# A change to a kernel

A Trainium2 kernel in raw Bass. Each change is traced through the code before it is run; then its result is given, and at the end why.

## The inputs

From the reference program:

~~~python
D_MODEL = 1024
BATCH = 1
SEQ = 256
DEPTH = 2
GRID_W = 64
CTX_LEN = 256
CONV_WIDTH = 3
D_CONV = 512
N_DIFF_HEADS = 4
DIFF_QK_DIM = 64
DIFF_V_DIM = 128
D_ATTN = N_DIFF_HEADS * DIFF_V_DIM
N_FOURIER_GROUPS = 8
FOURIER_GROUP = D_MODEL // N_FOURIER_GROUPS
D_FF = 4 * D_MODEL
Q_BLOCK = 128
ROPE_BASE = 10000.0
LN_EPS = 1e-6
SUBLN_EPS = 1e-5
DEEPNORM_ALPHA = (2.0 * DEPTH) ** 0.25
DEEPNORM_BETA = (8.0 * DEPTH) ** -0.25
N_EVEN = (DEPTH + 1) // 2
N_ODD = DEPTH // 2
COL_CONV = 3 * D_CONV
COL_Q = N_DIFF_HEADS * 2 * DIFF_QK_DIM
COL_K = N_DIFF_HEADS * 2 * DIFF_QK_DIM
COL_V = D_ATTN
Q0 = COL_CONV
K0 = Q0 + COL_Q
V0 = K0 + COL_K
D_IN = V0 + COL_V
N_MIXERS = 2
N_LAYERS_A = (DEPTH + 1) // 2
N_LAYERS_B = DEPTH // 2
FOX_HEADS = 16
FOX_HEAD_DIM = D_MODEL // FOX_HEADS
FOX_IN = 4 * D_MODEL + FOX_HEADS
RET_HEADS = 4
RET_QK_DIM = D_MODEL // RET_HEADS
RET_V_DIM = 2 * D_MODEL // RET_HEADS
RET_CHUNK = 128
N_GROUPS = 4
EXPERTS_PER_GROUP = 8
TOP_K = 2
EPS = 1e-6
def setup_inputs(seed=0):
    out = dict(first_inputs(seed))
    for name, value in second_inputs(seed + 1).items():
        if name != "x":
            out[name + "_2"] = value
    return out
def setup_inputs(seed=0):
    import zlib
    import numpy as np
    out = dict(_drawn_inputs(seed))
    spreads = {}
    factors = {'ada_b': 3.352,
     'lambda_qk': 6.393,
     'subln_g': 8.0,
     'ret_gn_gain_2': 5.215,
     'norm_mix_2': 3.089,
     'router_group_b_2': 5.549,
     'router_expert_b_2': 7.617,
     'norm_final_2': 2.88}
    for name, (base, spread) in spreads.items():
        noise = np.random.default_rng([zlib.crc32(name.encode()), seed]).standard_normal(out[name].shape)
        drawn = base * np.exp(spread * noise) if base else spread * noise
        out[name] = __import__('jax').numpy.asarray(drawn.astype(out[name].dtype))
    for name, factor in factors.items():
        out[name] = (out[name] * factor).astype(out[name].dtype)
    return out
~~~

## The kernel

This version passes the check below. Parts that the changes do not touch are left out, as marked.

~~~python
import math
from contextlib import ExitStack
import numpy as np
import concourse.bass as bass
from concourse import mybir
P = 128
D = 1024
KT = D // P
SEQ = 256
TT = SEQ // P
GRID_W = 64
DEPTH = 2
# ... lines 13 to 15 left out
FF = 4 * D
FOX_HEADS = 16
FOX_DIM = D // FOX_HEADS
# ... lines 19 to 24 left out
WARM = 8
# ... lines 26 to 50 left out
VEC2 = {"ln_g": 0, "ln_b": 32, "mix": 64, "ffn": 80, "final": 96, "subln": 104, "conv": 105}
N_VEC2 = 117
ROW_ROUTER = 256
N_ROW = 256 + DEPTH * (GROUPS + E)
NR = GROUPS + E
ADA_PE = 2
ADA_HEAD = 6
# ... lines 58 to 66 stand in the diff
    if 1 <= _s <= N_DIFF:
# ... lines 68 to 82 stand in the diff
                   ("ret_out", 8), ("moe_norm_1", 1), ("router_1", 2), ("hn_1", 4), ("combine_1", 4),
                   ("final_norm", 1), ("final", 4)]):
    TILES[_name] = _at
    _at += _n
def build(nc, A, out):
    f32, f32r, i32, u32 = mybir.dt.float32, mybir.dt.float32r, mybir.dt.int32, mybir.dt.uint32
    ALU, ACT, AX = mybir.AluOpType, mybir.ActivationFunctionType, mybir.AxisListType
    ds = bass.ds
    with ExitStack() as ctx:
# ... lines 92 to 100 left out
        dense_w = sb("dense_w", [P, RING, 2, D])
# ... lines 102 to 108 left out
        cond = work[:, D:D + KT * 32].rearrange("p (k n) -> p k n", k=KT)
        ada_rows = work[:, 0:D].rearrange("p (q n) -> p q n", q=2)
# ... lines 111 to 117 left out
        ew = expert_w[:, :, :].rearrange("p s n -> p (s n)")
# ... lines 119 to 121 left out
        def part(t, at, *shape):
            n = int(np.prod(shape))
            v = t[:, at:at + n]
            if len(shape) == 2:
                return v.rearrange("p (a b) -> p a b", a=shape[0])
            if len(shape) == 3:
                return v.rearrange("p (a b c) -> p a b c", a=shape[0], b=shape[1])
            return v
        pieces = ew.rearrange("p (s a n) -> p s a n", s=PIECES, a=2)
        wk = work[:, :]
# ... lines 132 to 141 left out
        dft = part(wk, 8192, N_DFT)
        vrow1 = part(wk, 9728, P)
        vrow2 = part(wk, 9856, P)
        x_tok = part(ew, 0, TT, D)
        ctx_tok = part(ew, 16384, TT, D)
        uu = part(ew, 20480, KT, 2, SEQ)
        z_tok = part(ew, 18432, TT, D)
# ... lines 149 to 156 stand in the diff
        kall = part(ew, 14336, 4, 512)
        v_all = part(ew, 16384, 4, 512)
        cat = part(ew, 18432, KT, SEQ)
        pdT = part(ew, 20480, 2, 4, SEQ)
        expd = part(ew, 22528, 2, 2, 512)
        dft_mid = part(ew, 16384, KT, TT, 256)
        def parts(name, place, at, shape):
            t = nc.alloc_sbuf_tensor_at(name, [P] + shape, f32r, offset=start_of[place] + 4 * at)
            return t[tuple(slice(None) for _ in range(len(shape) + 1))]
        w_high = parts("w_high", "expert_w", 0, [RING, 2, D])
        w_high_in = parts("w_high_in", "expert_w", 12288, [2, 2, D])
        w_high_fox = parts("w_high_fox", "work", 0, [2, 2, D])
        w_high_ret = parts("w_high_ret", "expert_w", 16384, [2, 2, D])
        w_low = parts("w_low", "dense_w", 0, [RING, 2, D])
# ... lines 171 to 180 left out
        pairs = {"mlp": parts("u_pairs_mlp", "work", 4096, [KT, 2, SEQ]), "second": parts("u_pairs", "expert_w", 8192, [KT, 2, SEQ]),
                 "hidden": parts("hidden_pairs", "expert_w", 8192, [4 * KT, 2, SEQ])}
        LOW, HIGH = 0, 1
        hidden = part(ew, 8192, 4 * KT, 2, SEQ)
        fq = [part(ew, 12288, 8, SEQ), part(ew, 14336, 8, SEQ)]
        fk = [part(ew, 16384, 8, SEQ), part(ew, 18432, 8, SEQ)]
        PAD = [FOX_DIM, 0]
        fv = part(ew, 20480, TT, D)
        fgate = part(ew, 22528, KT, SEQ)
# ... lines 190 to 194 left out
        hn_tok = part(wk, 0, TT, D)
# ... lines 196 to 200 left out
        y_sb = part(wk, 5632, D)
# ... lines 202 to 209 left out
        out_tok = part(wk, 8704, TT, D)
# ... lines 211 to 217 left out
        rv = part(ew, 16384, TT, 2048)
        rqk = part(ew, 20480, 16, SEQ)
# ... lines 220 to 251 left out
        NORMS = ["post1_0", "mod2_0", "post2_0", "mod1_1", "post1_1", "mod2_1", "post2_1"]
# ... lines 253 to 260 left out
        def out_of(name, n):
            return S("normed"), KT * ALL_NORMS.index(name) + n
        PAIRED = ["mod2_0", "mod2_1", "fox_norm", "ret_norm"]
        def paired(part, name, n):
            return S(f"pair_{part}"), KT * PAIRED.index(name) + n
        def bank(t):
            return ps[t % BANKS]
# ... lines 268 to 270 left out
            eng.wait_ge(evacuated[t % BANKS], t // BANKS + 1)
        def open_bank(pe, t, i=0):
            if t >= BANKS:
                pe.wait_ge(evacuated[t % BANKS], t // BANKS + i)
        def evac(ins, t):
            return ins.then_inc(evacuated[t % BANKS], 1)
        WEIGHTS = [("ada", [A["ada_w"][0][:, r * D:(r + 1) * D] for r in range(ADA_PE)], ["ada_0", "ada_1"])]
# ... lines 278 to 284 stand in the diff
        WEIGHTS += [("fox_in", [A["fox_w_in_2"][0][:, i * D:(i + 1) * D] for i in range(4)], ["fox_q", "fox_k", "fox_v", "fox_g"]),
                    ("fox_out", [A["fox_w_out_2"][0]], ["fox_out"]),
                    ("ret_in", [A["ret_w_in_2"][0][:, i * D:(i + 1) * D] for i in range(6)],
                     ["ret_q", "ret_k", "ret_v0", "ret_v1", "ret_g0", "ret_g1"]),
                    ("ret_out", [A["ret_w_out_2"][0][i * D:(i + 1) * D, :] for i in range(2)], [None, "ret_out"])]
        TILES_OF = {"ada": 2, "fox_v": 4, "ret_v0": 4, "ret_v1": 4}
        CHUNKS, SOURCE, LAST_TILE, USED, SPLIT_NO = [], [], [], [], []
        for name, blocks, tiles in WEIGHTS:
            for i, w in enumerate(blocks):
                for j in range(RING):
                    CHUNKS.append((name, i, j))
                    SOURCE.append(w[j * 2 * P:(j + 1) * 2 * P, :])
                    t = None
                    if j == RING - 1 and tiles[i] is not None:
                        at, more = tiles[i] if isinstance(tiles[i], tuple) else (tiles[i], 0)
                        t = TILES[at] + more + TILES_OF.get(name if name == "ada" else at, 8) - 1
                    LAST_TILE.append(t)
                    USED.append(sum(x is None for x in LAST_TILE))
                    SPLIT_NO.append(sum(x[0] != "ada" for x in CHUNKS))
        HIGH_OF, WAS, holds = [], [], {}
        for at, (name, i, j) in enumerate(CHUNKS):
            where = {"w_in": (w_high_in if i < 2 and j >= 2 else w_high, j % 2), "fox_out": (w_high_fox, j % 2), "ret_out": (w_high_ret, (4 * i + j) % 2)}.get(
                name, (w_high, at % RING))
            key = (name if name in ("fox_out", "ret_out") else "in" if where[0] is w_high_in else "", where[1])
            HIGH_OF.append(where[0][:, where[1]])
            WAS.append(holds.get(key) if name != "ada" and at - holds.get(key, 0) < RING else None)
            if name != "ada":
                holds[key] = at
        def chunk(name, i, j):
            return CHUNKS.index((name, i, j))
        def ada_tiles(r):
# ... lines 316 to 321 stand in the diff
            else:
                wait_tile(sp, LAST_TILE[at])
        def wait_chunk(eng, at):
            eng.wait_ge(dense_in[at % RING], 16 * (at // RING + 1))
        def split_high(act, at, scale=1.0):
            wait_chunk(act, at)
            if WAS[at] is not None:
# ... lines 329 to 338 left out
        def w_scale(at):
            return {("fox_in", 0): FOX_DIM ** -0.5, ("ret_in", 1): (D // RET_HEADS) ** -0.5}.get(CHUNKS[at][:2])
        def load_ada(queue, q):
            r, k = 2 + q // KT, q % KT
            if q >= HALVES:
                queue.wait_ge(S("ada_used"), q - HALVES + 1)
            queue.dma_start(ada_w[q % HALVES], A["ada_w"][r // 6][k * P:(k + 1) * P, (r % 6) * D:(r % 6 + 1) * D]).then_inc(
                S(f"ada_in_{q % HALVES}"), 16)
        block = ctx.enter_context(nc.Block())
        @block.sync
        def _(sp):
# ... lines 350 to 353 left out
            def load_expert(l, pair, s):
                if s < KT:
                    src = A["expert_w_gu_2"][l, ds(2 * pair, 2), s * P:(s + 1) * P, :]
                else:
                    src = A["expert_w_down_2"][l, ds(2 * pair, 2), (s - KT) * P:(s - KT + 1) * P, :]
                sp.dma_start(pieces[:, s], src.rearrange("a p n -> p a n")).then_inc(expert_in[s], 16)
            sp.dma_start(const[:, 0:N_FIRST], A["consts"][:, 0:N_FIRST]).then_inc(S("in_const"), 16)
            sp.dma_start(x_tok, A["x"][0].rearrange("(t p) d -> p t d", p=P)).then_inc(S("in_x"), 16)
            for at in range(chunk("w_in", 1, 0)):
                load(at)
            sp.dma_start(ctx_tok, A["ctx"][0].rearrange("(t p) d -> p t d", p=P)).then_inc(S("in_ctx"), 16)
            sp.dma_start(const[:, N_FIRST:], A["consts"][:, N_FIRST:]).then_inc(S("in_const_rest"), 16)
            for at in range(chunk("w_in", 1, 0), chunk("w1_0", 1, 0)):
                load(at)
            for at in range(chunk("w1_0", 1, 0), chunk("w1_1", 0, 0)):
                load(at)
            wait_tile(sp, TILES["fold_a"] + 1)
            sp.dma_start(dft, A["dft"]).then_inc(S("in_dft"), 16)
            for at in range(chunk("w1_1", 0, 0), chunk("ret_in", 0, 0)):
# ... lines 373 to 376 left out
            for l in range(DEPTH):
# ... lines 378 to 387 left out
                if l == 0:
# ... lines 389 to 392 left out
                    sp.dma_start(decay, A["decay"].rearrange("p (a b) -> p a b", a=RET_HEADS)).then_inc(S("in_decay"), 16)
# ... lines 394 to 406 left out
        def _(pe):
            mm = nc.tensor.matmul
            ident = K("ident")
            def by_rows(name, i, tile, tiles, piece, ready=None, opens=True, closes=True):
                for j in range(RING):
                    at = chunk(name, i, j)
                    pe.wait_ge(S("w_split"), SPLIT_NO[at])
                    if ready is not None:
                        ready(j)
                    for n in range(tiles):
                        if opens and j == 0:
                            open_bank(pe, tile + n)
                        for kk in range(2):
                            last = piece(bank(tile + n), n, 2 * j + kk, HIGH_OF[at][:, kk], w_low[:, at % RING, kk],
                                         opens and 2 * j + kk == 0, closes and 2 * j + kk == KT - 1)
                        if closes and j == RING - 1:
                            last.then_inc(tile_ready, 1)
                    if LAST_TILE[at] is None:
                        last.then_inc(rows_used, 1)
            def columns(high, low):
                def piece(out, n, k, w, w_rest, start, stop):
                    c = slice(n * P, (n + 1) * P)
                    mm(out[:, 0:SEQ], w[:, c], high[:, k, :], start=start, stop=False)
                    mm(out[:, 0:SEQ], w_rest[:, c], high[:, k, :], start=False, stop=False)
                    return mm(out[:, 0:SEQ], w[:, c], low[:, k, :], start=False, stop=stop)
                return piece
            def tokens(high, low):
                def piece(out, n, k, w, w_rest, start, stop):
# ... lines 435 to 437 left out
                    return mm(out[:, :], low[:, k, rows], w[:, c], start=False, stop=stop)
                return piece
            def halves(where, k0=0):
                x = pairs[where][:, k0:k0 + KT]
                return x[:, :, HIGH, :], x[:, :, LOW, :]
            def pairs_of(name):
                def ready(j):
                    pe.wait_ge(*paired("high", name, 2 * j + 2))
                    pe.wait_ge(*paired("low", name, 2 * j + 2))
                return ready
# ... lines 448 to 453 left out
            def squares_ready(name):
                def ready(k):
                    if k % 2 == 0:
                        pe.wait_ge(S("squares"), 4 * ALL_NORMS.index(name) + k // 2 + 1)
                return ready
            def keep_warm(t, n):
                open_bank(pe, t)
                for _ in range(n):
                    mm(bank(t)[:, 0:SEQ], ident, K("rope_cos"), start=True, stop=True)
            def layer_norm(name, src, ready, then=None):
# ... lines 464 to 466 left out
                then() if then is not None else keep_warm(t + 2, WARM)
            def rms_norm(name):
                stat(TILES[name], K("mean_d"), squares, KT, squares_ready(name))
                keep_warm(TILES[name] + 1, WARM)
# ... lines 471 to 485 left out
            def fold_ada(t, *rotations):
                for x, r in enumerate(rotations):
                    pe.wait_ge(S("ada_used"), KT * (r - 1))
                    open_bank(pe, t + x)
                    for n in range(KT):
                        last = mm(bank(t + x)[:, n:n + 1], ada_sum[r][:, n * P:(n + 1) * P], K("ones")[:, 0:1], start=True, stop=True)
                    last.then_inc(tile_ready, 1)
# ... lines 493 to 526 left out
            def keys_and_values(out, n, k, w, w_rest, start, stop):
                if n < 4:
                    c = slice(n * P, (n + 1) * P)
                    high, low = (x[:, k].rearrange("p a n -> p (a n)") for x in (uu_high, uu_low))
                    mm(out[:, :], w[:, c], high, start=start, stop=False)
                    mm(out[:, :], w_rest[:, c], high, start=False, stop=False)
                    return mm(out[:, :], w[:, c], low, start=False, stop=stop)
                src, c = (n - 4) // 2, slice((n % 2) * P, (n % 2 + 1) * P)
                mm(out[:, :], uu_high[:, k, src, c], w[:, 512:D], start=start, stop=False)
                mm(out[:, :], uu_high[:, k, src, c], w_rest[:, 512:D], start=False, stop=False)
                return mm(out[:, :], uu_low[:, k, src, c], w[:, 512:D], start=False, stop=stop)
            of_x = columns(uu_high[:, :, 0], uu_low[:, :, 0])
            by_rows("w_in", 0, TILES["w_in"], 8, of_x, lambda j: pe.wait_ge(S("uu_low"), 2 * j + 2))
            pe.wait_ge(S("z_ready"), 2 * TT)
            turn("zc", ctx_tok)
            by_rows("w_in", 1, TILES["w_in_1"], 8, of_x)
# ... lines 543 to 553 left out
            by_rows("w_in", 2, TILES["w_kv"], 8, keys_and_values, lambda j: pe.wait_ge(S("uu_low"), KT + 2 * j + 2))
            for n in range(4):
                wait_evac(pe, TILES["w_kv"] + n)
            swapped("rope_k", lambda n: kraw[:, n, :])
            for n in range(4):
                wait_evac(pe, TILES["w_kv"] + 4 + n)
            T0 = TILES["attn"]
            pe.wait_ge(S("q_zero"), 2)
            keep_warm(T0 + diff_tile(0, 0), WARM)
            for step in range(N_DIFF + 2):
                if step < N_DIFF:
                    pe.wait_ge(S("rope_q_out"), step // 2 + 1)
                    pe.wait_ge(S("rope_k_out"), step // 2 + 1)
                    for qt in range(TT):
                        for c in range(2):
                            t = T0 + diff_tile(step, 2 * qt + c)
# ... lines 570 to 572 left out
                if 1 <= step <= N_DIFF:
                    g = step - 1
                    for qt in range(TT):
                        t = T0 + diff_tile(g, 4 + qt)
# ... lines 577 to 581 left out
                    t = T0 + diff_tile(g, 6)
                    for qt in range(TT):
                        wait_evac(pe, T0 + diff_tile(g, 4 + qt))
                    open_bank(pe, t)
                    for kt in range(4):
                        last = mm(bank(t)[:, 0:SEQ], v_all[:, kt, g * P:(g + 1) * P], pdT[:, g % 2, kt, :],
                                  start=kt == 0, stop=kt == 3)
                    last.then_inc(tile_ready, 1)
                if step >= 2:
                    g = step - 2
                    t = T0 + diff_tile(g, 7)
# ... lines 593 to 607 stand in the diff
                    by_rows(f"w2_{l}", g, TILES[f"w2_{l}"], 8, columns(*halves("hidden", KT * g)), hidden_of(g), g == 0, g == 3)
                layer_norm(f"post2_{l}", resid, lambda k: wait_evac(pe, TILES[f"w2_{l}"] + k),
                           (lambda: fold_ada(TILES["fold_a"], 6, 7)) if l == 0 else None)
            mlp(0)
            layer_norm("mod1_1", h, lambda k: pe.wait_ge(*out_of("post2_0", k + 1)), lambda: fold_ada(TILES["fold_b"], 8, 9))
            pe.wait_ge(S("in_dft"), 16)
            for g in range(KT):
                t = TILES["dft_in"] + g
                pe.wait_ge(*out_of("mod1_1", g + 1))
# ... lines 617 to 621 left out
            for g in range(KT):
                t = TILES["dft_out"] + g
                wait_evac(pe, TILES["dft_in"] + g)
# ... lines 625 to 631 left out
            def spectrum_ready(j):
                wait_evac(pe, TILES["dft_out"] + 2 * j)
                wait_evac(pe, TILES["dft_out"] + 2 * j + 1)
            by_rows("fourier", 0, TILES["fourier"], 8, columns(spectrum_high, spectrum_low), spectrum_ready)
            mlp(1)
            keep_warm(TILES["fox_norm"], 2 * WARM)
# ... lines 638 to 645 left out
            second = halves("second")
            for i, name in enumerate(("fox_q", "fox_k", "fox_v", "fox_g")):
                by_rows("fox_in", i, TILES[name], 4 if i == 2 else 8, (tokens if i == 2 else columns)(*second),
                        None if i else pairs_of("fox_norm"))
# ... lines 650 to 687 left out
            by_rows("fox_out", 0, TILES["fox_out"], 8, columns(fgate_high, fgate_low), lambda j: pe.wait_ge(S("fgate_low"), 2 * j + 2))
            def experts(l):
# ... lines 690 to 772 left out
                for _ in range(WARM):
# ... lines 774 to 832 left out
            for i, name in enumerate(("ret_q", "ret_k", "ret_v0", "ret_v1", "ret_g0", "ret_g1")):
                by_rows("ret_in", i, TILES[name], 4 if i in (2, 3) else 8, (tokens if i in (2, 3) else columns)(*second),
                        None if i else pairs_of("ret_norm"))
# ... lines 836 to 863 left out
            keep_warm(TILES["ret_out"], 2 * WARM)
            for g in range(2):
                eight = slice(KT * g, KT * (g + 1))
                by_rows("ret_out", g, TILES["ret_out"], 8, columns(rgate_high[:, eight], rgate_low[:, eight]),
# ... lines 868 to 879 left out
        def _(act):
            fn = nc.scalar.activation
            def copy_out(t, dst, src, func=None, scale=1.0):
                wait_tile(act, t)
                return evac(fn(dst, src, func or ACT.Copy, scale=scale), t)
# ... lines 885 to 892 left out
            def ln_squares(name):
                square(name, centered, lambda p: act.wait_ge(S("centered"), 4 * NORMS.index(name) + p + 1))
                deviation(rstd, TILES[name] + 1)
            def take_ada(r):
                for q in range(2):
                    copy_out(ada_tiles(r)[q], ada_rows[:, q, :], bank(ada_tiles(r)[q])[:, :])
            def token_deviation(n, src):
# ... lines 900 to 906 left out
                fn(small[:, 70 + 8 * n:72 + 8 * n], small[:, 68 + 8 * n:70 + 8 * n], ACT.Sqrt, scale=1.0 / D,
                   bias=const[:, at:at + 1]).then_inc(S("token_deviation"), 1)
            def ln_out(name, dst, done):
                scale, shift = norm_affine(name)
                for k in range(KT):
                    act.wait_ge(S("standardized"), KT * NORMS.index(name) + k + 1)
# ... lines 913 to 921 left out
            def high_of_u(name, where):
                for k in range(KT):
                    act.wait_ge(*out_of(name, k + 1))
                    fn(pairs[where][:, k, HIGH, :], u[:, k, :], ACT.Copy).then_inc(S("pair_high"), 1)
# ... lines 926 to 928 left out
            def split_ahead(name, i, j, blocks, after=None):
# ... lines 930 to 932 left out
                elif after is not None:
                    split(after, 0, j)
            act.dma_start(vrow1, A["vec1"]).then_inc(S("in_small"), 16)
            act.dma_start(vrow2[0:N_VEC2, :], A["vec2"]).then_inc(S("in_small"), 16)
            act.dma_start(rows_in[:, :], A["rows"]).then_inc(S("in_small"), 16)
# ... lines 938 to 957 left out
            def take_proj(i):
                for n in range(8):
                    t = TILES[("w_in", "w_in_1")[i]] + n
                    copy_out(t, proj[:, 8 * i + n, :], bank(t)[:, 0:SEQ])
# ... lines 962 to 975 left out
            for n in range(4):
                t = TILES["w_kv"] + n
# ... lines 978 to 980 left out
            for n in range(4):
                copy_out(TILES["w_kv"] + 4 + n, v_all[:, n, :], bank(TILES["w_kv"] + 4 + n)[:, :])
            split("mix", 0, 0)
# ... lines 984 to 992 left out
            T0 = TILES["attn"]
            for step in range(N_DIFF + 2):
                if step < N_DIFF:
                    for n in range(4):
                        t = T0 + diff_tile(step, n)
# ... lines 998 to 1003 left out
                if 1 <= step <= N_DIFF:
                    g = step - 1
                    for qt in range(TT):
                        t = T0 + diff_tile(g, 4 + qt)
                        copy_out(t, pdT[:, g % 2, :, qt * P:(qt + 1) * P],
                                 bank(t)[:, :].rearrange("p (k n) -> p k n", k=4))
                    t = T0 + diff_tile(g, 6)
                    wait_tile(act, t)
                    if g >= 2:
                        wait_tile(act, T0 + diff_tile(g - 2, 7))
                    fn(sq_o[g % 2], bank(t)[:, 0:SEQ], ACT.Square).then_inc(S("sub_squares"), 1)
                    evac(fn(cat[:, 4 + g, :], bank(t)[:, 0:SEQ], ACT.Copy), t)
                if step >= 2:
# ... lines 1017 to 1019 left out
                    deviation(sub_rstd[g % 2], T0 + diff_tile(g, 7), 1)
                if step == 4:
                    split("mix", 0, 1)
                    high_of_head(0)
                    high_of_head(1)
                if step == 5:
                    split("mix", 0, 2)
                    high_of_head(2)
            split("mix", 0, 3)
            high_of_head(3)
            def mlp(l):
                w1, w2 = f"w1_{l}", f"w2_{l}"
                for j in range(2):
                    split(w1, 0, j)
                layer_norm(f"post1_{l}", h)
                ln_squares(f"mod2_{l}")
# ... lines 1036 to 1042 stand in the diff
                    fn(pairs["hidden"][:, n:n + 2, HIGH, :], hidden[:, n:n + 2, LOW, :], ACT.Copy).then_inc(S("hidden_high"), 1)
                for i in range(4):
                    for j in range(RING):
                        split_ahead(w1, i, j, 4, w2)
                        if i and j == 0:
# ... lines 1048 to 1054 stand in the diff
                    for j in range(RING):
                        split_ahead(w2, i, j, 4)
                        if i == 0 and j == 0:
                            squared(3, 3)
                layer_norm(f"post2_{l}", h)
            mlp(0)
            layer_norm("mod1_1", u)
            split("fourier", 0, 0)
            for g in range(KT):
                t = TILES["dft_in"] + g
                copy_out(t, dft_mid[:, g], bank(t)[:, :].rearrange("p (t n) -> p t n", t=TT))
                if g == 3:
                    split("fourier", 0, 1)
            for g in range(KT):
                t = TILES["dft_out"] + g
                wait_tile(act, t)
                fn(spectrum_high[:, g, :], bank(t)[:, 0:SEQ], ACT.Copy).then_inc(S("spectrum_high"), 1)
                if g in (1, 5):
                    split("fourier", 0, 2 + g // 4)
            mlp(1)
            for j in range(2):
                split("fox_in", 0, j)
            rms_squares("fox_norm", lambda p: act.wait_ge(*out_of("post2_1", 2 * p + 2)))
# ... lines 1078 to 1085 left out
            for i in range(4):
# ... lines 1087 to 1097 left out
                if i == 2:
                    for n in range(4):
                        copy_out(TILES["fox_v"] + n, fv[:, n // 2, (n % 2) * 512:(n % 2 + 1) * 512], bank(TILES["fox_v"] + n)[:, :])
                if i == 3:
                    for n in range(8):
                        copy_out(TILES["fox_g"] + n, fgate[:, n, :], bank(TILES["fox_g"] + n)[:, 0:SEQ], ACT.Sigmoid)
# ... lines 1104 to 1109 left out
            for step in range(FOX_HEADS // 2 + 1):
# ... lines 1111 to 1121 left out
                if step >= 1:
                    g = step - 1
                    for a in range(2):
# ... lines 1125 to 1127 left out
                        copy_out(t, fpT[:, a, :], bank(t)[:, 0:384])
# ... lines 1129 to 1133 left out
            def experts(l):
# ... lines 1135 to 1141 left out
                for q in (0, 2):
                    t = TILES[f"hn_{l}"] + q
                    copy_out(t, hn_tok[:, q // 2, 0:512], bank(t)[:, :])
# ... lines 1145 to 1190 left out
            for i in range(6):
                for j in range(RING):
                    split_ahead("ret_in", i, j, 6)
                if i in (2, 3):
                    for n in range(4):
                        t = TILES[f"ret_v{i - 2}"] + n
                        c0 = (i - 2) * D + (n % 2) * 512
                        copy_out(t, rv[:, n // 2, c0:c0 + 512], bank(t)[:, :])
                if i < 2:
                    for n in range(8):
                        t = TILES[("ret_q", "ret_k")[i]] + n
                        copy_out(t, rraw[:, 8 * i + n, :], bank(t)[:, 0:SEQ])
                if i in (4, 5):
                    for n in range(8):
                        t = TILES[f"ret_g{i - 4}"] + n
                        copy_out(t, rgate[:, 8 * (i - 4) + n, :], bank(t)[:, 0:SEQ], ACT.Silu)
            for n in range(8):
                t = TILES["ret_pv"] + n
                copy_out(t, ro[:, 2 * n:2 * n + 2, :], bank(t)[:, :].rearrange("p (k n) -> p k n", k=2))
# ... lines 1210 to 1230 left out
        def _(dve):
# ... lines 1232 to 1243 left out
            def low_of_u(name, where):
                for k in range(KT):
                    dve.wait_ge(*out_of(name, k + 1))
                    dve.wait_ge(*paired("high", name, k + 1))
                    V.tensor_tensor(pairs[where][:, k, LOW, :], u[:, k, :], pairs[where][:, k, HIGH, :].bitcast(f32),
# ... lines 1249 to 1252 left out
            def split_ahead(name, i, j, blocks, after=None):
# ... lines 1254 to 1256 left out
                elif after is not None:
# ... lines 1258 to 1261 left out
            def standardize(name, src, idle=None):
                t = TILES[name]
                wait_tile(dve, t)
                if NORMS.index(name):
                    dve.wait_ge(S("standardized"), KT * NORMS.index(name))
# ... lines 1267 to 1270 left out
                dve.wait_ge(S("centered"), 4 * NORMS.index(name) + 4)
# ... lines 1272 to 1286 left out
            def add_ada(q):
                r, k = 2 + q // KT, q % KT
                dve.wait_ge(S(f"ada_in_{q % HALVES}"), 16 * (q // HALVES + 1))
                if k == 0:
                    V.tensor_scalar(ada_sum[r], ada_w[q % HALVES], cond_col[:, k:k + 1], None, ALU.mult).then_inc(S("ada_used"), 1)
                else:
                    dve.wait_ge(S("ada_used"), q)
                    V.scalar_tensor_tensor(ada_sum[r], ada_w[q % HALVES], cond_col[:, k:k + 1], ada_sum[r], ALU.mult,
# ... lines 1295 to 1301 stand in the diff
                wait_tile(dve, t)
                evac(V.tensor_tensor(mod_all[:, 8 * r:8 * r + 8, 0], bank(t)[:, 0:KT],
                                     vec[:, VEC1["ada_b"] + 8 * r:VEC1["ada_b"] + 8 * r + 8], ALU.add), t)
                wait_evac(dve, t)
                if r % 6 in (1, 4):
                    link(V.tensor_scalar(mod_all[:, 8 * r:8 * r + 8, 0], mod_all[:, 8 * r:8 * r + 8, 0], 1.0, None, ALU.add))
            mod_all = mod[:, :, :, :].rearrange("p l m a -> p (l m) a")
# ... lines 1309 to 1325 left out
            def token_stats(n, src):
                at = 64 + 8 * n
                link(V.tensor_reduce(small[:, at:at + 2], src, AX.X, ALU.add))
                V.tensor_scalar(small[:, at + 2:at + 4], small[:, at:at + 2], -1.0 / D, None, ALU.mult).then_inc(S("token_mean"), 1)
# ... lines 1330 to 1399 left out
            add_ada(0)
            token_standard(1, ctx_tok, ctx_tok)
            add_ada(1)
            split("w_in", 1, 0)
            add_ada(2)
# ... lines 1405 to 1407 left out
            for q in range(3, 8):
                add_ada(q)
# ... lines 1410 to 1412 left out
            for q in range(8, 14):
                add_ada(q)
# ... lines 1415 to 1417 left out
                    wait_evac(dve, TILES["w_in_1" if b == 2 else "w_in"] + (4 * b + n) % 8)
            dve.wait_ge(S("in_const_rest"), 16)
            rope_q()
            add_ada(14)
            add_ada(15)
            split("w_in", 2, 2)
            conv(0)
# ... lines 1425 to 1431 stand in the diff
                roped("rope_k", b, kraw[:, two, :], 1.0, 2 + b)
                V.tensor_tensor(kall[:, two, 0:SEQ], rope_a, rope_b, ALU.add).then_inc(S("rope_k_out"), 1)
                dve.wait_ge(S("rope_k_out"), b + 1)
            def low_of_cat(n):
                low_in_place(cat_low[:, n, :], cat[:, n, :], cat_high[:, n, :], "cat_high", n + 1, "cat_low")
            dve.wait_ge(S("lam_exps"), 1)
            link(V.tensor_tensor(small[:, 6:7], small[:, 5:6], small[:, 4:5], ALU.subtract))
            link(V.tensor_scalar(small[:, 7:8], small[:, 6:7], LAM_INIT, None, ALU.subtract))
            link(V.tensor_scalar(small[:, 8:9], vcol(P + VEC2["subln"]), 1.0 - LAM_INIT, None, ALU.mult))
            T0 = TILES["attn"]
            for step in range(N_DIFF + 2):
                if step < N_DIFF:
                    for n in range(4):
                        t = T0 + diff_tile(step, n)
                        wait_tile(dve, t)
                        V.tensor_reduce(small[:, 16 + n:17 + n], bank(t)[:, :], AX.X, ALU.max, negate=True).then_inc(S("diff_max"), 1)
                    for qt in range(TT):
                        for c in range(2):
                            wait_evac(dve, T0 + diff_tile(step, 2 * qt + c))
# ... lines 1451 to 1454 left out
                        if step:
                            wait_tile(dve, T0 + diff_tile(step - 1, 4 + qt))
                        V.scalar_tensor_tensor(pd[:, qt, :], expd[:, qt, 1, :], small[:, 129 + 2 * qt:130 + 2 * qt],
                                               expd[:, qt, 0, :], ALU.mult, ALU.add).then_inc(S("pd_ready"), 1)
                if step >= 2:
                    g = step - 2
                    inv_std(sub_rstd[g % 2], T0 + diff_tile(g, 7))
# ... lines 1462 to 1470 stand in the diff
                        low_of_cat(n)
                    split("mix", 0, 1)
                    low_of_cat(4)
                    low_of_cat(5)
                if step == 5:
                    split("mix", 0, 2)
                    low_of_cat(6)
            split("mix", 0, 3)
# ... lines 1479 to 1482 left out
                    t = TILES[name] + k
                    wait_tile(dve, t)
                    evac(V.scalar_tensor_tensor(resid[:, k, :], bank(t)[:, 0:SEQ], mcol(l, gate + k), resid[:, k, :],
                                                ALU.mult, ALU.add), t)
            def mlp(l):
                name = "mix" if l == 0 else "fourier"
                residual(name, l, G1)
# ... lines 1490 to 1497 stand in the diff
                def low_of_hidden(i, p):
                    n = 8 * i + 2 * p
                    dve.wait_ge(S("hidden_high"), 16 * l + 4 * i + p + 1)
                    V.tensor_tensor(pairs["hidden"][:, n:n + 2, LOW, :], hidden[:, n:n + 2, LOW, :],
                                    pairs["hidden"][:, n:n + 2, HIGH, :].bitcast(f32), ALU.subtract).then_inc(S("hidden_ready"), 1)
                for i in range(4):
                    for j in range(RING):
                        split_ahead(w1, i, j, 4, w2)
                        if i and j < 2:
                            low_of_hidden(i - 1, 2 * j)
# ... lines 1508 to 1513 stand in the diff
                        if i == 0 and j < 2:
                            low_of_hidden(3, 2 * j)
                            low_of_hidden(3, 2 * j + 1)
                        if l == 0:
                            add_rest(16 + 4 * i + j)
                residual(w2, l, G2)
                layer_norm(f"post2_{l}", resid)
                if l == 0:
                    for x in range(2):
                        take_fold(TILES["fold_a"] + x, 6 + x)
                dve.wait_ge(*out_of(f"post2_{l}", KT))
            mlp(0)
            layer_norm("mod1_1", h)
            for x in range(2):
                take_fold(TILES["fold_b"] + x, 8 + x)
            split("fourier", 0, 0)
            split("fourier", 0, 1)
            for g in range(KT):
                t = TILES["dft_out"] + g
# ... lines 1533 to 1535 left out
                if g in (3, 7):
                    split("fourier", 0, 2 + g // 4)
            mlp(1)
            for j in range(2):
                split("fox_in", 0, j)
            rms_norm("fox_norm", lambda k: vcol(P + VEC2["mix"] + k))
# ... lines 1542 to 1600 left out
            def experts(l):
# ... lines 1602 to 1636 left out
                index, number = (rt[:, b:b + 4].rearrange("p (t c) -> p t c", t=TT) for b in (18, 22))
                link(V.tensor_copy(index, topi[:, 2:4, 0:2]))
                link(V.scalar_tensor_tensor(number, rt[:, 16:18].unsqueeze(2).broadcast_to([P, TT, 2]), float(EPG), index,
# ... lines 1640 to 1796 left out
            rms_norm("ret_norm", lambda k: vcol(P + VEC2["mix"] + 8 + k))
# ... lines 1798 to 1858 left out
                V.tensor_copy(out_tok[:, q // 2, 512:1024], bank(t)[:, :]).then_inc(S("out_dve"), 1)
        @block.gpsimd
        def _(pool):
            pool.wait_ge(S("mod_ready"), 1)
            for q in range(16):
                load_ada(pool, q)
            wait_tile(pool, TILES["w_in_1"] + 7)
# ... lines 1866 to 1872 stand in the diff
            pool.dma_start(forget_w[:, :, :], A["fox_w_in_2"][0, :, 4 * D:4 * D + FOX_HEADS].rearrange(
                "(k p) n -> p k n", p=P)).then_inc(S("in_late"), 16)
            pool.dma_start(forget_b[:, :], A["fox_b_f_2"].rearrange("a n -> n a")).then_inc(S("in_late"), 16)
            for l in range(DEPTH):
                name = f"mod2_{l}"
                scale, shift = norm_affine(name)
                for k in range(KT):
# ... lines 1880 to 1889 stand in the diff
                    nc.gpsimd.memset(x[PAD[a]:PAD[a] + FOX_DIM, :, :], 0.0).then_inc(S("fox_pads"), 1)
            pool.wait_ge(S("fox_pads"), 4)
            for a in range(2):
                ones_k, ones_q = PAD[a], PAD[a] + 32
                nc.gpsimd.memset(fk[a][ones_k:ones_k + 1, :, :], 1.0).then_inc(S("fox_pads"), 1)
                nc.gpsimd.memset(fq[a][ones_q:ones_q + 1, :, :], 1.0).then_inc(S("fox_pads"), 1)
            pool.wait_ge(S("fox_pads"), 8)
# ... lines 1897 to 1904 left out
def constants():
# ... lines 1906 to 1913 left out
    put("mean_d", 1.0 / D)
# ... lines 1915 to 1954 left out
_DIRECT = ["x", "ctx", "ada_w", "mlp_w1", "mlp_w2", "w_in", "w_out_mix", "w_out_fourier", "fox_w_in_2", "fox_b_f_2",
           "fox_w_out_2", "ret_w_in_2", "ret_w_out_2", "expert_w_gu_2", "expert_w_down_2"]
def layout(inputs):
    get = {k: np.asarray(v) for k, v in inputs.items()}
    arrays = {k: np.ascontiguousarray(get[k]) for k in _DIRECT}
    arrays["vec1"] = np.concatenate([get[k].reshape(-1, P) for k in ("c", "c_ctx", "ada_b", "ret_gn_gain_2")])
    arrays["vec2"] = np.concatenate([get[k].reshape(-1, P) for k in
                                     ("ln_g", "ln_b", "norm_mix_2", "norm_ffn_2", "norm_final_2", "subln_g", "conv_w")])
    arrays["rows"] = np.concatenate([get["lambda_qk"].reshape(1, -1)] + [
        get[k][l].reshape(1, -1) for l in range(DEPTH) for k in ("router_group_b_2", "router_expert_b_2")], axis=1)
    arrays["router_w"] = np.concatenate([get["router_group_w_2"], get["router_expert_w_2"]], axis=2)
    arrays["consts"], arrays["dft"], arrays["decay"] = constants()
    return arrays
def declare(nc, arrays):
    A = {k: nc.dram_tensor(f"in_{k}", v.shape, mybir.dt.from_np(v.dtype), kind="ExternalInput").ap()
         for k, v in arrays.items()}
    return A, nc.dram_tensor("out_0", (1, SEQ, D), mybir.dt.float32, kind="ExternalOutput").ap()
def kernel(**inputs):
# ... lines 1973 to 1976 left out
    A, out = declare(nc, arrays)
    build(nc, A, out)
    r = run(nc, [{f"in_{k}": v for k, v in arrays.items()}], core_ids=[0])
    return r.results[0]["out_0"]
~~~

## The check

Each version is built for the chip and then run in the instruction-level simulator with its race detector on. The run must end, and the outputs must be finite and agree with the reference within bounds. A version can fail by a data race, a semaphore race, a deadlock, NaN or inf, wrong values, a read of memory that it has not written, or a refusal by the build. The simulator fills memory that was never written with NaN and refuses most reads of bytes that still belong to an earlier tile.

## Change 1, to the kernel above

~~~diff
--- before.py
+++ after.py
@@ -58,9 +58,10 @@
 HALVES = 4
 ADA_AT = {}
 for _x in range(24):
-    ADA_AT.setdefault(2 + 2 * _x // 3, []).append(32 + _x)
+    ADA_AT.setdefault(2 + 2 * _x // 3, []).append(24 + _x)
 for _x in range(24):
-    ADA_AT.setdefault(18 + 7 * _x // 12, []).append(56 + _x)
+    ADA_AT.setdefault(18 + 7 * _x // 12, []).append(48 + _x)
+FOLDED_AT = {1: (2, 3), 2: (4,)}
 ATTN = []
 for _s in range(N_DIFF + 2):
     ATTN += [(_s, _n) for _n in range(4) if _s < N_DIFF]
@@ -68,15 +69,14 @@
         ATTN += [(_s - 1, 4), (_s - 1, 5), (_s - 1, 6)]
     if _s >= 2:
         ATTN += [(_s - 2, 7)]
-    if 1 <= _s <= 2:
-        ATTN += [("f", 2 * _s), ("f", 2 * _s + 1)]
+    ATTN += [("f", _r) for _r in FOLDED_AT.get(_s, ())]
 TILES = {}
 _at = 0
 for _name, _n in ([("vecs", 2), ("x", 4), ("ada_0", 2), ("z", 4), ("ada_fold_0", 2), ("ada_1", 2),
                    ("ada_fold_1", 2), ("w_in", 8), ("zc", 4), ("w_in_1", 8), ("rope_q", 2),
-                   ("w_kv", 8), ("rope_k", 2), ("attn", len(ATTN)), ("mix", 8), ("post1_0", 2), ("mod2_0", 2), ("w1_0", 32), ("w2_0", 8),
-                   ("post2_0", 2), ("fold_a", 2), ("mod1_1", 2), ("fold_b", 2), ("dft_in", 8), ("dft_out", 8), ("fourier", 8), ("post1_1", 2), ("fold_c", 2),
-                   ("mod2_1", 2), ("w1_1", 32), ("w2_1", 8), ("post2_1", 2),
+                   ("w_kv", 8), ("rope_k", 2), ("attn", len(ATTN)), ("mix", 8), ("post1_0", 2), ("mod2_0", 2), ("w1_0", 33), ("w2_0", 8),
+                   ("post2_0", 2), ("fold_a", 2), ("mod1_1", 2), ("fold_b", 2), ("dft_in", 8), ("dft_out", 8), ("fourier", 8), ("post1_1", 2), ("fold_c", 1),
+                   ("mod2_1", 2), ("w1_1", 33), ("w2_1", 8), ("post2_1", 2),
                    ("fox_norm", 1), ("forget", 1), ("fox_q", 8), ("fox_k", 8), ("fox_v", 4), ("fox_g", 8), ("fox_attn", 40), ("fox_out", 8),
                    ("moe_norm_0", 1), ("router_0", 2), ("hn_0", 4), ("combine_0", 4),
                    ("ret_norm", 1), ("ret_q", 8), ("ret_k", 8), ("ret_v0", 4), ("ret_v1", 4), ("ret_g0", 8), ("ret_g1", 8), ("ret_scores", 4), ("ret_pv", 8), ("gn_mean", 4), ("gn_var", 4),
@@ -149,8 +149,8 @@
         proj = part(ew, 8192, 16, SEQ)
         flat_u = u.rearrange("p k n -> p (k n)")
         ada_w = [flat_u[:, 0:D], flat_u[:, D:2 * D], part(wk, 2048, D), part(wk, 3072, D)]
-        ada_sum = {2: part(wk, 0, D), 3: part(wk, 1024, D), 4: part(wk, 4096, D), 5: part(wk, 5120, D), 6: part(wk, 8192, D),
-                   7: part(wk, 9216, D), 8: part(wk, 10240, D), 9: part(ew, 8192, D), 10: part(ew, 9216, D), 11: part(ew, 10240, D)}
+        ada_sum = {2: part(wk, 0, D), 3: part(wk, 1024, D), 4: part(wk, 4096, D), 5: part(wk, 10240, D), 6: part(wk, 8192, D),
+                   7: part(wk, 9216, D), 8: part(wk, 10240, D), 9: part(ew, 8192, D), 10: part(ew, 9216, D), 11: part(wk, 10240, D)}
         cond_col = small[:, 48:56]
         kraw = part(ew, 12288, 4, SEQ)
         qrot = [part(ew, 13312, 4, SEQ), part(wk, 10240, 4, SEQ)]
@@ -278,7 +278,7 @@
         WEIGHTS += [("w_in", [A["w_in"][0][:, i * D:(i + 1) * D] for i in range(3)], ["w_in", "w_in_1", "w_kv"]),
                     ("mix", [A["w_out_mix"][0]], ["mix"])]
         for l in range(DEPTH):
-            WEIGHTS += [(f"w1_{l}", [A["mlp_w1"][l][:, i * D:(i + 1) * D] for i in range(4)], [(f"w1_{l}", 8 * i) for i in range(4)]),
+            WEIGHTS += [(f"w1_{l}", [A["mlp_w1"][l][:, i * D:(i + 1) * D] for i in range(4)], [(f"w1_{l}", 8 * i + i // 2) for i in range(4)]),
                         (f"w2_{l}", [A["mlp_w2"][l][i * D:(i + 1) * D, :] for i in range(4)], [None, None, None, f"w2_{l}"])]
             if l == 0:
                 WEIGHTS += [("fourier", [A["w_out_fourier"][0]], ["fourier"])]
@@ -316,6 +316,8 @@
             return [TILES[f"ada_{r}"] + q for q in range(2)] + [TILES[f"ada_fold_{r}"] + q for q in range(2)]
         def diff_tile(head, n):
             return ATTN.index((head, n))
+        def hidden_tile(l, n):
+            return TILES[f"w1_{l}"] + n + n // 16
         def wait_used(sp, at):
             if LAST_TILE[at] is None:
                 sp.wait_ge(rows_used, USED[at])
@@ -593,15 +595,20 @@
                     pe.wait_ge(S("sub_squares"), g + 1)
                     open_bank(pe, t)
                     mm(bank(t)[:, 0:SEQ], K("mean_v"), sq_o[g % 2], start=True, stop=True).then_inc(tile_ready, 1)
-                if 1 <= step <= 2:
-                    fold_ada(T0 + ATTN.index(("f", 2 * step)), 2 * step, 2 * step + 1)
+                if step in FOLDED_AT:
+                    fold_ada(T0 + ATTN.index(("f", FOLDED_AT[step][0])), *FOLDED_AT[step])
             by_rows("mix", 0, TILES["mix"], 8, columns(cat_high, cat_low), lambda j: pe.wait_ge(S("cat_low"), 2 * j + 2))
+            def fold_last():
+                fold_ada(TILES["fold_c"], 10)
+                keep_warm(TILES["mod2_1"], WARM // 2)
             def mlp(l):
                 layer_norm(f"post1_{l}", resid, lambda k: wait_evac(pe, TILES["mix" if l == 0 else "fourier"] + k),
-                           (lambda: fold_ada(TILES["fold_c"], 10, 11)) if l else None)
+                           fold_last if l else None)
                 layer_norm(f"mod2_{l}", h, lambda k: pe.wait_ge(*out_of(f"post1_{l}", k + 1)))
                 for i in range(4):
-                    by_rows(f"w1_{l}", i, TILES[f"w1_{l}"] + 8 * i, 8, columns(*halves("mlp")), None if i else pairs_of(f"mod2_{l}"))
+                    by_rows(f"w1_{l}", i, hidden_tile(l, 8 * i), 8, columns(*halves("mlp")), None if i else pairs_of(f"mod2_{l}"))
+                    if i == 1:
+                        fold_ada(TILES[f"w1_{l}"] + 16, 11 if l else 5)
                 def hidden_of(g):
                     return lambda j: pe.wait_ge(S("hidden_ready"), 16 * l + 4 * g + j + 1)
                 for g in range(4):
@@ -1036,7 +1043,7 @@
                 ln_out(f"mod2_{l}", pairs["mlp"][:, :, HIGH, :], "pair_high")
                 def squared(i, p):
                     n = 8 * i + 2 * p
-                    for t in (TILES[w1] + n, TILES[w1] + n + 1):
+                    for t in (hidden_tile(l, n), hidden_tile(l, n + 1)):
                         wait_evac(act, t)
                     fn(hidden[:, n:n + 2, LOW, :], hidden[:, n:n + 2, HIGH, :], ACT.Square).then_inc(S("hidden_square"), 1)
                     act.wait_ge(S("hidden_square"), 16 * l + 4 * i + p + 1)
@@ -1048,7 +1055,8 @@
                             squared(i - 1, 3)
                     for p in range(4):
                         for n in (8 * i + 2 * p, 8 * i + 2 * p + 1):
-                            copy_out(TILES[w1] + n, hidden[:, n, HIGH, :], bank(TILES[w1] + n)[:, 0:SEQ], ACT.Relu)
+                            t = hidden_tile(l, n)
+                            copy_out(t, hidden[:, n, HIGH, :], bank(t)[:, 0:SEQ], ACT.Relu)
                         if p:
                             squared(i, p - 1)
                 for i in range(4):
@@ -1295,7 +1303,7 @@
                                            ALU.add).then_inc(S("ada_used"), 1)
             def add_rest(step):
                 for q in ADA_AT.get(step, ()):
-                    if q in (56, 64, 72):
+                    if q in (56, 64):
                         dve.wait_ge(rows_used, USED[chunk("w2_0", 0, q // KT - 7)])
                     add_ada(q)
             def take_fold(t, r):
@@ -1425,7 +1433,7 @@
             split("w_in", 2, 3)
             for n in range(1, 4):
                 conv(n)
-            for q in range(16, 32):
+            for q in range(16, 24):
                 add_ada(q)
             for b in range(2):
                 two = slice(2 * b, 2 * b + 2)
@@ -1462,9 +1470,8 @@
                     wait_evac(dve, T0 + diff_tile(g, 6))
                     V.scalar_tensor_tensor(cat[:, 4 + g, :], cat[:, 4 + g, :], small[:, 8:9], sub_rstd[g % 2],
                                            ALU.mult, ALU.mult).then_inc(S("sub_out"), 1)
-                if 1 <= step <= 2:
-                    for r in (2 * step, 2 * step + 1):
-                        take_fold(T0 + ATTN.index(("f", r)), r)
+                for r in FOLDED_AT.get(step, ()):
+                    take_fold(T0 + ATTN.index(("f", r)), r)
                 if step == 4:
                     split("mix", 0, 0)
                     for n in range(4):
@@ -1490,8 +1497,7 @@
                 w1, w2 = f"w1_{l}", f"w2_{l}"
                 layer_norm(f"post1_{l}", resid, idle=lambda: split(w1, 0, 0))
                 if l:
-                    for x in range(2):
-                        take_fold(TILES["fold_c"] + x, 10 + x)
+                    take_fold(TILES["fold_c"], 10)
                 dve.wait_ge(*out_of(f"post1_{l}", KT))
                 layer_norm(f"mod2_{l}", h, idle=lambda: split(w1, 0, 1))
                 low_of_u(f"mod2_{l}", "mlp")
@@ -1508,6 +1514,11 @@
                             low_of_hidden(i - 1, 2 * j + 1)
                         if l == 0:
                             add_rest(4 * i + j)
+                        elif 2 <= 4 * i + j < 6:
+                            add_ada(68 + 2 * (4 * i + j))
+                            add_ada(69 + 2 * (4 * i + j))
+                        if (i, j) == (2, 2):
+                            take_fold(TILES[w1] + 16, 11 if l else 5)
                 for i in range(4):
                     for j in range(RING):
                         split_ahead(w2, i, j, 4)
@@ -1866,7 +1877,7 @@
             for c in range(2):
                 other = slice((1 - c) * DIFF_QK, (2 - c) * DIFF_QK)
                 nc.gpsimd.memset(qrot[c][other, :, :], 0.0).then_inc(S("q_zero"), 1)
-            for q in range(16, 32):
+            for q in range(16, 24):
                 load_ada(pool, q)
             for l in range(DEPTH):
                 pool.dma_start(router_w[:, l], A["router_w"][l].rearrange("(k p) n -> p k n", p=P)).then_inc(S("in_late"), 16)
@@ -1880,10 +1891,9 @@
                     pool.wait_ge(S("standardized"), KT * NORMS.index(name) + k + 1)
                     nc.gpsimd.tensor_scalar(u[:, k, :], centered[:, k, :], scale(k), shift(k), ALU.mult, ALU.add).then_inc(
                         S("normed"), 1)
-                if l == 0:
-                    pool.wait_ge(*paired("low", name, KT))
-                    for q in range(32, 80):
-                        load_ada(pool, q)
+                pool.wait_ge(*paired("low", name, KT))
+                for q in range(72, 80) if l else range(24, 72):
+                    load_ada(pool, q)
             wait_tile(pool, TILES["w2_1"] + 7)
             for a in range(2):
                 for x in (fq[a], fk[a]):
~~~

### Trace

**1. Hunks in order.**
- `ADA_AT`: the first 24 entries become q 24..47, the next 24 become q 48..71. `FOLDED_AT` is new.
- `ATTN` and `TILES`: attention loses the tile of rotation 5. `w1_0` and `w1_1` grow from 32 to 33 tiles, and `fold_c` shrinks to 1.
- `ada_sum[5]` and `ada_sum[11]` both move to wk 10240 (work).
- `WEIGHTS`: the last-tile offsets of w1 become `8 * i + i // 2`.
- `hidden_tile` is new: `n + n // 16`.
- PE: attention folds, `fold_last`, shifted w1 tiles, and `fold_ada(TILES[f"w1_{l}"] + 16, ...)` after i == 1.
- ACT: `squared` and the Relu copies use `hidden_tile`.
- DVE: `add_rest` guard without 72; q 16..23 before attention; folds by `FOLDED_AT`; one fold at `fold_c`; l = 1 adds; `take_fold` at (2, 2).
- Pool: loads 16..23, then 24..71 in layer 0 and 72..79 in layer 1.

**2. Ada coverage.** With `r, k = 2 + q // KT, q % KT`, rotation 4 is q 16..23, 5 is 24..31, 8 is 48..55, 10 is 64..71 and 11 is 72..79. DVE adds 16..23 early and 24..71 through `ADA_AT`. In layer 1 steps 2..5 add `68 + 2*step` and the next: 72,73, 74,75, 76,77, 78,79. Every q occurs once and in order, as do the Pool loads, so the `ada_in` counts `16 * (q // HALVES + 1)` match.

**3. Does rotation 5 exist before its fold?** x = 0..7 gives keys 2,2,3,4,4,5,6,6. q 31 is therefore added at step 6, which is (i, j) = (1, 2). `fold_ada` waits `ada_used` >= 8 * 4 = 32, which q 31 supplies. For rotation 11 it waits 80, which q 79 supplies at step 5. Both waits can be met by adds that stand earlier in DVE's order than the fold.

**4. Buffers of the moved sums.** The "mlp" pairs occupy work 4096..8191, so the old place of rotation 5 at 5120 would overlap them; 10240..11263 does not. Rotation 8 uses the same 10240 range, but its first add, q 48, has key 18, after `take_fold` of 5 at step 10 in DVE order. `take_fold` has `wait_tile(dve, t)`, so the fold's matmuls have finished reading before q 48 overwrites. Rotation 11 overwrites rotation 8 only in layer 1, after `take_fold(TILES["fold_b"] + x, 8 + x)`. Dropping 72 from the guard follows from leaving the ew 10240 range. `qrot[1]` also lies there, but attention precedes these adds.

**5. Tile numbering.** Block i starts at `hidden_tile(l, 8 * i)`: offsets 0, 8, 17, 25. The `WEIGHTS` offsets 0, 8, 17, 25 agree, each with 7 added for the last tile. The fold owns offset 16. Block 2 owns 17..24 and block 3 owns 25..32, filling 33 tiles. PE issues block 1, the fold, then block 2, so `tile_ready` order matches.

**6. How many banks are there?** `by_rows` keeps 8 accumulating tiles open over the j loop, so `BANKS` is at least 8. The Trainium skill's page "PSUM — Partial Sum Buffer" gives eight 2 KiB banks per partition, and the 512-column fp32 outputs fill one each. Hence `BANKS` is 8, and w1 offsets 8, 16 and 24 use one bank: tile 8 of block 1, the fold, and n = 7 of block 2.

**7. What does PE wait for in block 2?** At j == 0, `open_bank(pe, tile + n)` precedes each n. For n = 0..6 the predecessors in the banks are offsets 9..15, which ACT copies out in block 1. For n = 7 the tile is offset 24, and `pe.wait_ge(evacuated[t % BANKS], t // BANKS + i)` with i = 0 requires every earlier tile of that bank to be evacuated, the fold at 16 included. Its evacuation is `evac(V.tensor_tensor(mod_all[...` in `take_fold`, on DVE. The question is whether DVE reaches it without PE passing n = 7.

**8. Where DVE stands.** The body of each trip begins with `split_ahead(w1, i, j, 4, w2)`, and the new `take_fold` comes last, under `(i, j) == (2, 2)`. Part of `split_ahead` is left out. The distance follows from the counts: two w1 chunks are split beforehand, `idle=lambda: split(w1, 0, 0)` and `split(w1, 0, 1)`; w1 has 16 calls with `after` = w2, and w2 has 16 calls without any prior split of its own. So 14 w1 chunks plus 2 w2 chunks fall to the first 16 calls, and 14 w2 chunks to the rest: two chunks ahead. The printed `split(after, 0, j)` is one chunk per call. Trips (2, 0), (2, 1), (2, 2) thus split (2, 2), (2, 3), (3, 0).

**9. What does splitting (3, 0) need?** Eight K tiles at two per chunk make `RING` 4, so (3, 0) takes the dense slot of (2, 0). `wait_chunk` demands `16 * (at // RING + 1)`, namely the load of (3, 0) itself. `w_low` is the same memory as `dense_w`, so that load must wait until PE has used (2, 0); `wait_used` does this with `sp.wait_ge(rows_used, USED[at])`, since `LAST_TILE` of (2, 0) is None. The head of `load` is left out, but without that wait the load would overwrite weights PE is reading.

**10. When does (2, 0) count as used?** In `by_rows`, `last.then_inc(rows_used, 1)` stands after the whole n loop of j = 0. PE must pass n = 7 first. The chain is:
- PE at block 2, j = 0, n = 7 waits for the fold's evacuation by DVE.
- DVE at (2, 2) is still in `split_ahead`, waiting for chunk (3, 0), before `take_fold`.
- SP's load of (3, 0) waits for `rows_used` of (2, 0).
- That increment waits for PE to pass n = 7.

This is a cycle. ACT cannot break it: its own `split_ahead(w1, 2, 2, ...)` also waits for chunk (3, 0), and it never evacuates the fold.

**11. Is the cycle schedule-dependent?** Could the fold be evacuated earlier on a fast run? No: DVE is one in-order stream, and the `take_fold` of this fold appears once in layer 0, after that split. Unchanged tiles do not suffer this, because ACT copies block 1 out before its splits of the block 2 trips, so offsets 8..15 are released before chunk (3, 0) is needed. DVE's evacuation falls one look-ahead trip too late.

**12. Remaining places.** `fold_last` folds rotation 10 in the single `fold_c` tile, then `keep_warm(TILES["mod2_1"], WARM // 2)` writes a tile that the next statistic reopens, in the pattern of the default `keep_warm(t + 2, WARM)`. The attention folds pair `FOLDED_AT[step]` on PE with the same tuple on DVE. Layer 1 repeats the cycle with rotation 11, but layer 0 is reached first.

**13. Weighing.** The ada arithmetic, buffer sharing and tile offsets close. The fold in the middle of w1 does not: PE, DVE and the weight load wait on one another in layer 0 on every schedule, before any output is written. The forecast is a hang.

Verdict before the run: it deadlocks (chance of passing: 4 in 100).

### Result

The version deadlocked.

~~~text
DeadlockException: Deadlock detected!
simulate(): machine quiescent with 47 timeline(s) still parked — deadlock:
  core 0 I-10296: parked on SemWait { wait: SyncWait { sync_type: semaphore, id: 109, ant_name: Some("dense_in_0"), wait_mode: sem_ge_imm, wait_value: Some(160), wait_reg: None }, receive_overhead_ns: 8 }
  core 0 I-12152: parked on SemWait { wait: SyncWait { sync_type: semaphore, id: 206, ant_name: Some("w_high_ready"), wait_mode: sem_ge_imm, wait_value: Some(29), wait_reg: None }, receive_overhead_ns: 7 }
  core 0 I-13921: parked on SemWait { wait: SyncWait { sync_type: semaphore, id: 145, ant_name: Some("ada_used"), wait_mode: sem_ge_imm, wait_value: Some(37), wait_reg: None }, receive_overhead_ns: 8 }
  core 0 I-143: parked on SemWait { wait: SyncWait { sync_type: semaphore, id: 126, ant_name: Some("rows_used"), wait_mode: sem_ge_imm, wait_value: Some(25), wait_reg: None }, receive_overhead_ns: 0 }
[cut]
~~~

## Trying a fix

Step 10 found this. The dense_in_0 wait for 160 and w_high_ready wait for 29 concern chunk (3, 0), index 36. SP's rows_used wait for 25 is USED of (2, 0). The ada_used wait for 37, likely Pool loading q 40, is downstream: DVE stands before (2, 2)'s adds.

~~~diff
--- before.py
+++ after.py
@@ -1518,5 +1518,5 @@
                             add_ada(68 + 2 * (4 * i + j))
                             add_ada(69 + 2 * (4 * i + j))
-                        if (i, j) == (2, 2):
+                        if (i, j) == (2, 1):
                             take_fold(TILES[w1] + 16, 11 if l else 5)
                 for i in range(4):
~~~

At (2, 1) DVE evacuates the fold before it needs chunk (3, 0). Its own split there needs only (2, 3), whose load waits for block 1. The fold itself needs block 1, ACT's evacuation of offset 8 and q 31 or q 79, all earlier. Rotation 11 is cured likewise. What remains is a fault the hang hid: layer 1's late loads into shared work space or the reused 10240 range, whose left-out users cannot all be checked. Chance of passing: 85 in 100.

The patched version passed the check.

The run confirms that the fold's evacuation at (2, 1) breaks the cycle, and that the hidden fault the forecast allowed for does not show in the check; the patched version was not run on a chip. The patch cures the fault and keeps the whole change. It gives up one trip of slack: DVE waits for the fold before the work of (2, 2). The end of trip (2, 0) would serve by the same order (not run).

## Why change 1 failed

The rule is that the signal a wait needs must not itself depend, directly or through other waits, on passing that wait; the cycle is read from the code. Before the change all 32 tiles of w1 were evacuated by ACT, which copies a block out before its splits of the next block's trips, and every fold lay outside the w1 blocks. The cycle consists of semaphore waits, so a chip would hang too (not run).

The trace in hindsight. The forecast was right, with the real cause. Steps 7 to 10 decided it, and they hold: the bank shared by offsets 16 and 24, the look-ahead to chunk (3, 0), and the use of chunk (2, 0). Steps 8 and 9 rested on the left-out parts of `split_ahead` and `load`; the message's numbers bear out both. The failing version stopped in layer 0, so step 12's repeat in layer 1 was never reached; the patched version moves that fold to trip (2, 1) too.

To carry over. When a tile is inserted into a run of weight blocks, find which later tile reuses its bank, and check that the inserted tile's evacuation precedes, in the order of the engine that evacuates it, every look-ahead wait that needs the block holding that later tile.
